# A change to a kernel

A Trainium2 kernel in Tile. Each change is traced through the code before it is run; then its result is given, and at the end why.

## The inputs

From the reference program:

~~~python
D_MODEL = 1024
BATCH = 1
SEQ = 256
DEPTH = 2
A_PAIRS = ((128, 1), (512, 4), (2048, 16))
A_GROUPS = len(A_PAIRS)
A_HEADS = 4
A_HEAD_DIM = 128
A_GROUP_WIDTH = A_HEADS * A_HEAD_DIM
A_QKV_WIDTH = A_GROUPS * A_GROUP_WIDTH
A_OUT = A_GROUP_WIDTH
A_BLOCK = 128
ROPE_THETA = 500000.0
ROT_DIM = A_HEAD_DIM // 4
B_HEAD_DIM = 128
B_HEADS = D_MODEL // B_HEAD_DIM
B_WIDTH = B_HEADS * B_HEAD_DIM
CONV_K = 4
CHUNK = 64
IN_WIDTHS = (A_QKV_WIDTH, A_QKV_WIDTH, A_QKV_WIDTH,
             3 * B_WIDTH,
             B_WIDTH,
             B_HEADS,
             B_HEADS,
             D_MODEL, D_MODEL)
N_IN = int(sum(IN_WIDTHS))
IN_SPLITS = [int(s) for s in np.cumsum(IN_WIDTHS)[:-1]]
D_FF = 2816
N_EXPERTS = 8
TOP_K = 2
D_EXPERT = 3584
N_DENSE = (DEPTH + 1) // 2
N_MOE = DEPTH // 2
DN_ALPHA = (2 * DEPTH) ** 0.25
DN_BETA = (8 * DEPTH) ** -0.25
LN_EPS = 1e-5
RMS_EPS = 1e-6
kernel_name = "hybrid_dilated_attn_gated_deltanet_moe_deepnorm"
~~~

The reference program's inputs, by name, type and shape:

~~~text
x: float32 [1, 256, 1024]
positions: int32 [1, 256]
w_in: float32 [2, 1024, 10768]
conv_w: float32 [2, 4, 3072]
a_log: float32 [2, 8]
dt_bias: float32 [2, 8]
dn_norm_w: float32 [2, 128]
w_branch_a: float32 [2, 512, 1024]
w_branch_b: float32 [2, 1024, 1024]
w_out: float32 [2, 1024, 1024]
ln1_g: float32 [2, 1024]
ln1_b: float32 [2, 1024]
ffn_w_gate: float32 [1, 1024, 2816]
ffn_w_up: float32 [1, 1024, 2816]
ffn_w_down: float32 [1, 2816, 1024]
router_w: float32 [1, 1024, 8]
moe_w_gate: float32 [1, 8, 1024, 3584]
moe_w_up: float32 [1, 8, 1024, 3584]
moe_w_down: float32 [1, 8, 3584, 1024]
ln2_g: float32 [2, 1024]
ln2_b: float32 [2, 1024]
~~~

## The kernel

This version passes the check below. Parts that the changes do not touch are left out, as marked.

~~~python
import math
from contextlib import ExitStack
import numpy as np
import concourse.bass as bass
import concourse.tile as tile
from concourse import mybir
F32 = mybir.dt.float32
F32R = mybir.dt.float32r
BF16 = mybir.dt.bfloat16
I32 = mybir.dt.int32
U32 = mybir.dt.uint32
AF = mybir.ActivationFunctionType
OP = mybir.AluOpType
AX = mybir.AxisListType
PSUM = bass.MemoryType.PSUM
P = 128
D = 1024
S = 256
DEPTH = 2
ALPHA = (2 * DEPTH) ** 0.25
LN_EPS = 1e-5
RMS_EPS = 1e-6
D_FF = 2816
NE = 8
D_EXP = 3584
RANKS = (0, 1, 5, 2, 6, 3, 7, 4)
NARROW = (1, 2, 3, 4)
NEG = -1.0e30
C_QB, C_Z, C_BA, C_GA, C_GB = 4608, 7680, 8704, 8720, 9744
INV_FREQ = (500000.0 ** (-np.arange(0, 32, 2, dtype=np.float64) / 32)).astype(np.float32)
def f32(ap):
    return ap.bitcast(F32)
def hlf(tiles):
    def f(k, t):
        x = tiles[k // 2][:, k % 2]
        return x[:, t * P:(t + 1) * P], x[:, S + t * P:S + (t + 1) * P]
    return f
def trunk_blocks():
    for l in range(DEPTH):
        def sq(key, c0, n=512):
            for kg in range(2):
                yield key + (kg,), "w_in", l, 4 * kg, 4, c0, n
# ... lines 43 to 56 left out
        for kg in range(2):
            for f in range(2):
                yield ("wo", l, f, kg), "w_out", l, 4 * kg, 4, f * 512, 512
        if l % 2 == 0:
            for c in range(6):
                n = min(512, D_FF - c * 512)
                for nm, w in (("fg", "ffn_w_gate"), ("fu", "ffn_w_up")):
                    for kg in range(2):
                        yield (nm, c, kg), w, 0, 4 * kg, 4, c * 512, n
            for kg in range(6):
                for f in range(2):
                    yield ("fd", kg, f), "ffn_w_down", 0, 4 * kg, min(4, 22 - kg * 4), f * 512, 512
def moe_pieces(nm, c, j):
    first = 12 * c + {"mg": 0, "mu": 4, "md": 8}[nm] + 2 * j
    return first, first + 1
def lay_out(inputs):
    def piece(w, r0, c0, n):
        return w[..., r0 * P:(r0 + 2) * P, c0:c0 + n].reshape(w.shape[:-2] + (2, P, n)).swapaxes(-3, -2).reshape(
            w.shape[:-2] + (P, 2 * n))
    blocks = [(w, l, r0 + h, c0, n) for _, w, l, r0, kb, c0, n in trunk_blocks() for h in range(0, kb, 2)]
    trunk = np.zeros((len(blocks), P, 1024), np.float32)
    for i, (w, l, r0, c0, n) in enumerate(blocks):
        trunk[i, :, :2 * n] = piece(inputs[w][l], r0, c0, n)
    moe = np.empty((NE, 84, P, 1024), np.float32)
    for c in range(7):
        for j in range(2):
            for h in range(2):
                for nm, w in (("mg", "moe_w_gate"), ("mu", "moe_w_up")):
                    moe[:, moe_pieces(nm, c, j)[h]] = piece(inputs[w][0], 4 * j + 2 * h, 512 * c, 512)
                moe[:, moe_pieces("md", c, j)[h]] = piece(inputs["moe_w_down"][0], 4 * c + 2 * h, 512 * j, 512)
    return {"trunk": trunk, "moe": moe}
class Stream:
    def __init__(self, k, raw, spl):
        self.k, self.raw_cap, self.spl_cap = k, raw, spl
        self.subs = []
        self.key = {}
        self.raw = {}
        self.split = {}
        self.n_dma = 0
        self.n_split = 0
        self.retired = 0
        self.done_subs = set()
        self.share = False
    def caps(self, raw, spl):
        self.raw_cap, self.spl_cap = raw, spl
    def add(self, key, srcs, n, plain=False):
        first = len(self.subs)
        self.subs += [(src, n, plain) for src in srcs]
        self.key[key] = list(range(first, len(self.subs)))
    def dma_to(self, i):
        while self.n_dma <= min(i, len(self.subs) - 1):
            src, n, _ = self.subs[self.n_dma]
            if callable(src):
                src = src()
            t = self.k.k4([P, 2, 512], name="raw")
            self.k.nc.sync.dma_start(t[:, :, :n], src[:, :2 * n].rearrange("p (k n) -> p k n", k=2))
            self.raw[self.n_dma] = t
            self.n_dma += 1
    def advance(self, need=0):
        k, nc = self.k, self.k.nc
        top = min(max(self.retired + self.spl_cap - 1, need), len(self.subs) - 1)
        while self.n_split <= top:
            i = self.n_split
            _, n, plain = self.subs[i]
            self.dma_to(i)
            raw = self.raw.pop(i)
            if plain:
                self.split[i] = (raw, None, 2, n)
                self.n_split += 1
                self.dma_to(self.n_split + self.raw_cap - 1)
                continue
            hi = k.k4([P, 2, 512], F32R, name="whi")
            lo = k.k4([P, 2, 512], F32R, name="wlo")
            share = self.share
            k.last_act = nc.scalar.copy(hi[:, :, :n], raw[:, :, :n])
            for r, a, b in [(raw[:, j:j + 1], j, j + 1) for j in range(2)] if share else [(raw, 0, 2)]:
                ins = (nc.gpsimd if share and a else nc.vector).tensor_tensor(lo[:, a:b, :n], r[:, :, :n],
                                                                              f32(hi)[:, a:b, :n], op=OP.subtract)
                if not (share and a):
                    k.last_dve = ins
            self.split[i] = (hi, lo, 2, n)
            self.n_split += 1
            self.dma_to(self.n_split + self.raw_cap - 1)
        self.dma_to(self.n_split + self.raw_cap - 1)
    def use(self, s):
        self.advance(s)
        return self.split[s]
    def retire(self, s):
        self.done_subs.add(s)
        del self.split[s]
        while self.retired in self.done_subs:
            self.done_subs.discard(self.retired)
            self.retired += 1
class Kern:
    def __init__(self, tc, A, out):
        self.tc, self.nc, self.A, self.out = tc, tc.nc, A, out
        self.chains = []
        self.fronts = []
        self.flags = set()
        self.unit = 0
    def add_chain(self, gen, name, gap=2, front=False):
        c = [gen, name, -100, gap]
        if front:
            self.fronts.append(c)
        else:
            self.chains.append(c)
    def step_chain(self, c):
        try:
            r = next(c[0])
        except StopIteration:
            (self.fronts if c in self.fronts else self.chains).remove(c)
            self.flags.add(c[1])
            return True
        if r is not None:
            return False
        c[2] = self.unit
        return True
    def tick(self, n=3):
        self.unit += 1
        ran = 0
        for c in list(self.fronts):
            if self.step_chain(c):
                break
        for c in list(self.chains):
            if ran >= n:
                break
            if self.unit - c[2] < c[3]:
                continue
            if self.step_chain(c):
                ran += 1
    def finish(self, names):
        guard = 0
        while not all(n in self.flags for n in names):
            self.unit += 1
            for c in list(self.fronts) + list(self.chains):
                self.step_chain(c)
            guard += 1
            assert guard < 10000, (names, [c[1] for c in self.chains])
    def run(self, gen, n=3):
        for _ in gen:
            self.tick(n)
    def traced(self):
        return self.nc.cur_bb.bb.instructions
    def as_written(self, first):
        last = {}
        for n, ins in enumerate(self.traced()):
            if ins.engine not in (mybir.EngineType.PE, mybir.EngineType.DVE, mybir.EngineType.Activation) or n < first:
                continue
            if ins.engine in last:
                self.tc.add_manual_dep(ins, last[ins.engine].name, mybir.DependencyInfo(
                    mybir.DependencyClass.NoSync, mybir.DependencyReason.DATA), reason="as written")
            last[ins.engine] = ins
    def k4(self, shape, dt=F32, name="k4"):
        return self.sp.tile(shape, dt, name=name, tag="k4", bufs=self.n4)
    def k2(self, shape, dt=F32, name="k2"):
        return self.sp.tile(shape, dt, name=name, tag="k2", bufs=self.n2)
    def xa(self, shape, name):
        return self.mp.tile(shape, F32, name=name, tag="xa", bufs=2)
    def acc(self, name="acc"):
        return self.pp.tile([P, 512], F32, name=name, tag="acc", bufs=4)
    def bg(self, name="bg"):
        return self.pp.tile([P, 512], F32, name=name, tag="bg", bufs=4)
    def small(self, shape, name, bufs=1, dt=F32):
        return self.mp.tile(shape, dt, name=name, tag=name, bufs=bufs)
    def transpose_hl(self, src_blocks, dst, k0, t):
        nc = self.nc
        n = len(src_blocks)
        ps = self.bg("tp")
        for j, b in enumerate(src_blocks):
            nc.tensor.transpose(ps[:, j * P:(j + 1) * P], b, self.ident)
        for j in range(0, n, 2):
            v = ps[:, j * P:(j + 2) * P].rearrange("p (k c) -> p k c", c=P)
            d = dst[(k0 + j) // 2]
            hi = d[:, :, t * P:(t + 1) * P]
            self.last_act = nc.scalar.copy(hi, v)
            self.last_dve = nc.vector.tensor_tensor(d[:, :, S + t * P:S + (t + 1) * P], v, f32(hi), op=OP.subtract)
    def hl(self, kb, name):
        return [self.k4([P, 2, 512], F32R, name=name) for _ in range(kb // 2)]
    def constants(self):
        nc, A = self.nc, self.A
        cp = self.cp
        jp = cp.tile([P, P], I32, name="jp")
        nc.gpsimd.iota(jp, pattern=[[1, P]], base=0, channel_multiplier=-1)
        self.ident = cp.tile([P, P], F32, name="ident")
        nc.vector.tensor_scalar(self.ident, jp[:, :P], 0.0, None, op0=OP.is_equal)
        self.ones = cp.tile([P, P], F32, name="ones")
        nc.vector.memset(self.ones, 1.0)
        self.jp = jp
    def constants2(self):
        nc = self.nc
        cp = self.cp
        jp = self.jp
        self.triU = cp.tile([P, P], F32, name="triU")
        nc.vector.tensor_scalar(self.triU, jp[:, :P], 0.0, None, op0=OP.is_ge)
        self.triS = cp.tile([P, P], BF16, name="triS")
        nc.vector.tensor_scalar(self.triS, jp[:, :P], 0.0, None, op0=OP.is_gt)
        self.ones16 = cp.tile([P, P], BF16, name="ones16")
        nc.vector.memset(self.ones16, 1.0)
        self.mbD = cp.tile([P, P], F32, name="mbD")
        nc.vector.tensor_scalar(self.mbD, jp[:, :P], 0.0, NEG, op0=OP.is_lt, op1=OP.mult)
        self.mhalf = cp.tile([P, 16], F32, name="mhalf")
        nc.vector.memset(self.mhalf, -0.5)
    def masks(self):
        nc = self.nc
        cp = self.cp
        di = self.k2([P, S], I32, name="di")
        nc.gpsimd.iota(di, pattern=[[-1, S]], base=P, channel_multiplier=1)
        self.amask = []
        ok = self.k2([P, 2, S], F32, name="mk_ok")
        mi = self.k2([P, S], I32, name="mk_i")
        for g, dil in enumerate((1, 4, 16)):
            m = cp.tile([P, S], BF16, name=f"am{g}")
            nc.vector.tensor_scalar(ok[:, 0], di, 0.0, None, op0=OP.is_lt)
            if dil == 1:
                nc.vector.tensor_scalar(ok[:, 1], di, 128.0, None, op0=OP.is_gt)
            else:
                nc.vector.tensor_scalar(mi, di, dil - 1, None, op0=OP.bitwise_and)
                nc.vector.tensor_scalar(ok[:, 1], mi, 0.0, None, op0=OP.is_gt)
            nc.vector.tensor_tensor(ok[:, 0], ok[:, 0], ok[:, 1], op=OP.add)
            nc.vector.tensor_scalar(m, ok[:, 0], 0.0, NEG, op0=OP.is_gt, op1=OP.mult)
            self.amask.append(m)
            yield
        pi = self.k2([P, 2, P], I32, name="mk_p")
        nc.gpsimd.iota(pi[:, 0], pattern=[[0, P]], base=0, channel_multiplier=1)
        nc.gpsimd.iota(pi[:, 1], pattern=[[1, P]], base=0, channel_multiplier=0)
# ... lines 282 to 288 left out
        self.lmask = cp.tile([P, P], BF16, name="lm")
# ... lines 290 to 295 left out
    def rope_tables(self):
# ... lines 297 to 321 left out
        self.cos2 = self.cp.tile([P, 2, 2, 16], F32, name="cos2")
        self.sin2 = self.cp.tile([P, 2, 2, 16], F32, name="sin2")
# ... lines 324 to 327 left out
    def behind(self, *ins):
        es = ExitStack()
        for i in ins:
            es.enter_context(self.tc.issue_after(i.ins))
        return es
    def x_parts(self, t):
        for h in range(2):
            with self.behind(*([self.last_act, self.last_dve] if h or t else [])):
                self.transpose_hl([self.x[t][:, (h * 4 + k) * P:(h * 4 + k + 1) * P] for k in range(4)], self.xhl, h * 4, t)
    def x_late(self):
        for _ in range(2):
            yield
        with self.behind(self.last_pe):
            self.x_parts(1)
    def start_up(self):
        with self.behind(self.last_act, self.last_dve):
            self.prep_layer_small(self.L)
        yield
        with self.behind(self.last_act, self.last_dve):
            self.rope_tables()
        for _ in self.masks():
            yield
    def plan(self):
        W, A = self.W, self.A
# ... lines 352 to 356 left out
        def piece(r, j):
            if r == 0:
                return A["moe"][0, j]
            def src():
                if r not in self.reg:
                    self.reg[r] = self.nc.values_load(self.eidi[0:1, r:r + 1], engines=(mybir.EngineType.SP,), min_val=0,
                                                      max_val=NE - 1)
                return A["moe"][bass.ds(self.reg[r], 1), j].rearrange("o p n -> (o p) n")
            return src
        def add(nm, r, c, j):
            W.add((nm, r, c, j), [piece(r, i) for i in moe_pieces(nm, c, j)], 512, nm == "md" and self.plain(r))
        for i, r in enumerate(RANKS):
            for c in range(7):
# ... lines 370 to 378 left out
    def plain(self, r):
        return r not in NARROW
    def gemm(self, keys, accs, x, first=True, last=True, tiles=(0, 1)):
        nc, W = self.nc, self.W
        subs = [(s, k0) for key, k0 in keys for k0, s in zip(range(k0, 99, 2), W.key[key])]
        for i, (s, k0) in enumerate(subs):
            hi, lo, kb, n = W.use(s)
            for kk in range(kb):
                st = first and i == 0 and kk == 0
                en = last and i == len(subs) - 1 and kk == kb - 1
                for t in tiles:
                    xh, xl = x(k0 + kk, t)
                    o = accs[t][:, :n]
                    nc.tensor.matmul(o, lhsT=xh, rhs=hi[:, kk, :n], start=st, stop=False)
                    nc.tensor.matmul(o, lhsT=xh, rhs=lo[:, kk, :n], start=False, stop=False)
                    nc.tensor.matmul(o, lhsT=xl, rhs=hi[:, kk, :n], start=False, stop=en)
                if kk == kb - 1:
                    W.retire(s)
                yield
    def gemm_hold(self, groups, accs, x, first=True):
# ... lines 399 to 401 left out
        for t in range(2):
            for s, j, k0 in order:
                hi, lo, kb, n = W.use(s)
                for kk in range(kb):
                    st = first and (s, k0) == subs[j][0] and kk == 0
                    en = (s, k0) == subs[j][-1] and kk == kb - 1
                    xh, xl = x(k0 + kk, t)
                    o = accs[t][j][:, :n]
                    nc.tensor.matmul(o, lhsT=xh, rhs=hi[:, kk, :n], start=st, stop=False)
                    nc.tensor.matmul(o, lhsT=xh, rhs=lo[:, kk, :n], start=False, stop=False)
                    self.last_pe = nc.tensor.matmul(o, lhsT=xl, rhs=hi[:, kk, :n], start=False, stop=en)
                if t == 1:
                    W.retire(s)
                yield
            yield t
    def hold(self, groups, accs, x, done, first=True):
        for r in self.gemm_hold(groups, accs, x, first):
            if r is None:
                self.tick()
            else:
                done(r)
    def load_layer_small(self, l, q):
        nc, A = self.nc, self.A
        L = {}
# ... lines 426 to 430 left out
        def bc(v, n):
            return bass.AP(tensor=v.tensor, offset=v.offset, ap=[[0, P], [1, n]])
# ... lines 433 to 438 left out
    def prep_layer_small(self, L):
        nc = self.nc
        L["w16p"] = self.narrow_parts(L["w16"], 16)
        ps = self.bg("cwT")
        nc.tensor.transpose(ps[:, :96], L["cw"], self.ident[:96, :96])
        L["cwT"] = self.small([P, 96], "cwT", 1)
        nc.scalar.copy(L["cwT"], ps[:, :96])
        nc.scalar.activation(L["al"][:, 0], L["al"][:, 0], AF.Exp)
# ... lines 447 to 463 left out
    def narrow_parts(self, w, n):
        nc = self.nc
        p = self.small([P, 8, 2 * n], f"wn{n}", 1, F32R)
        nc.scalar.copy(p[:, :, :n], w)
        nc.vector.tensor_tensor(p[:, :, n:], w, f32(p)[:, :, :n], op=OP.subtract)
        return p
    def beta_decay(self, L):
        nc = self.nc
        yield from self.wait(("start",))
        ba = self.small([P, 2, 16], "ba2", 1)
        for t in range(2):
            o = yield from self.narrow(L["w16p"], 16, "ba", t)
            nc.vector.tensor_copy(ba[:, t], o)
            yield
        beta = self.small([P, 2, 8], "beta", 1)
        nc.scalar.activation(beta, ba[:, :, :8], AF.Tanh, scale=0.5)
        nc.vector.tensor_scalar(beta, beta, 0.5, 0.5, op0=OP.mult, op1=OP.add)
        x = self.small([P, 2, 8], "sp_x", 1)
        bc = lambda a: a[:, None, :].to_broadcast([P, 2, 8])
        nc.vector.tensor_tensor(x, ba[:, :, 8:], bc(L["al"][:, 1]), op=OP.add)
        u = self.small([P, 2, 8], "sp_u", 1)
        nc.vector.scalar_tensor_tensor(u, x, -1.0, x, op0=OP.mult, op1=OP.min)
        nc.scalar.activation(u, u, AF.Exp)
        q = self.small([P, 2, 8], "sp_q", 1)
        nc.vector.tensor_scalar(q, u, 2.0, None, op0=OP.add)
        nc.vector.reciprocal(q, q)
        nc.vector.tensor_tensor(u, u, q, op=OP.mult)
        nc.vector.tensor_tensor(q, u, u, op=OP.mult)
        s = self.small([P, 2, 8], "sp_s", 1)
        nc.vector.tensor_scalar(s, q, 2.0 / 17, 2.0 / 15, op0=OP.mult, op1=OP.add)
        for c in (13, 11, 9, 7, 5, 3, 1):
            nc.vector.tensor_tensor(s, s, q, op=OP.mult)
            nc.vector.tensor_scalar(s, s, 2.0 / c, None, op0=OP.add)
        nc.vector.tensor_tensor(s, s, u, op=OP.mult)
        nc.vector.scalar_tensor_tensor(x, x, 0.0, s, op0=OP.max, op1=OP.add)
        g = self.small([P, 2, 8], "g", 1)
        nc.vector.scalar_tensor_tensor(g, x, -1.0, bc(L["al"][:, 0]), op0=OP.mult, op1=OP.mult)
        yield from self.lag(8)
        ps = self.bg("G")
        gf = g.rearrange("p t h -> p (t h)")
        nc.tensor.matmul(ps[:, 0:16], lhsT=self.triU, rhs=gf, start=True, stop=True)
        nc.tensor.matmul(ps[:, 16:32], lhsT=self.ones, rhs=gf, start=True, stop=True)
        G = self.small([P, 2, 8], "G", 1)
        nc.vector.tensor_copy(G, ps[:, 0:16].rearrange("p (t h) -> p t h", t=2))
        ex = self.small([P, 2, 8], "eG", 1)
        et = self.small([P, 2, 8], "eT", 1)
        nc.vector.tensor_tensor(et, ps[:, 16:32].rearrange("p (t h) -> p t h", t=2), G, op=OP.subtract)
        nc.scalar.activation(et, et, AF.Exp)
        nc.scalar.activation(ex, G, AF.Exp, scale=1.0)
        nc.vector.tensor_scalar(ex, ex, -1.0, None, op0=OP.mult)
        L.update(beta=beta, G=G, neG=ex, eT=et)
    def qb_gemm(self, l, half, part, L):
# ... lines 516 to 518 left out
        for s, k0 in subs:
            hi, lo, kb, n = W.use(s)
            for kk in range(2):
                k = k0 + kk
                for b in range(4):
                    o = a[b // 2][:, (b % 2) * S:(b % 2 + 1) * S]
                    w = slice(b * P, (b + 1) * P)
                    nc.tensor.matmul(o, lhsT=hi[:, kk, w], rhs=self.xhl[k // 2][:, k % 2, :S],
                                     start=(k == 0 and b % 2 == 0), stop=False,
                                     skip_group_check=True)
                    nc.tensor.matmul(o, lhsT=hi[:, kk, w], rhs=self.xhl[k // 2][:, k % 2, S:], start=False, stop=False,
                                     skip_group_check=True)
                    nc.tensor.matmul(o, lhsT=lo[:, kk, w], rhs=self.xhl[k // 2][:, k % 2, :S], start=False, stop=(k == 7),
                                     skip_group_check=True)
                if kk == 1:
# ... lines 534 to 543 left out
    def conv(self, L, half, part, b, cv):
# ... lines 545 to 547 left out
        y = self.mp.tile([P, S], F32, name="cy", tag="cy", bufs=3)
        th = self.mp.tile([P, S], F32, name="cth", tag="cth", bufs=3)
# ... lines 550 to 561 left out
    def wait(self, *names):
        while not all(n in self.flags for n in names):
            yield "wait"
    def stats(self, l, L, half):
        nc = self.nc
        yield from self.wait(*[("conv", l, half, p, b) for p in range(2) for b in range(4)], ("bd", l))
        H = [P, 4, P]
# ... lines 569 to 598 left out
    def pin(self, f, *a, **kw):
        return self.tc.keep_in_program_order(f(*a, **kw))
# ... lines 601 to 604 left out
        def blocks(t, h):
            return bass.AP(tensor=t.tensor, offset=t.offset + h * P, ap=[[n * 4 * P + n, P // n], [4 * P, n], [1, n]])
# ... lines 607 to 641 left out
    def delta(self, l, L, half, c):
# ... lines 643 to 648 left out
        H = [P, 4, P]
# ... lines 650 to 669 left out
        LT = self.k2(H, name="LT")
        AT = self.k2(H, name="AT")
# ... lines 672 to 688 left out
        E = self.k2(H, name="E")
# ... lines 690 to 767 left out
        for h in range(4):
            o = ps[:, h * P:(h + 1) * P]
            nc.tensor.matmul(o, lhsT=AT[:, h], rhs=vw[:, h], start=True, stop=(c == 0))
            if c == 1:
                nc.tensor.matmul(o, lhsT=qE[:, h], rhs=Sst[:, h], start=False, stop=True)
        ot = self.k2(H, name="ot")
        nc.scalar.copy(ot, v4(ps))
# ... lines 775 to 795 left out
    def at_gemm(self, l, g, part, L):
        nc = self.nc
        a = [self.acc("at0"), self.acc("at1")]
        x = self.k4([P, 2, 512], name="qkv"[part] + "n")
        keys = [(("at", l, g, part, kg), 4 * kg) for kg in range(2)]
        if (g, part) == (0, 0):
            for r in self.gemm_hold([keys], {t: [a[t]] for t in range(2)}, hlf(self.xhl)):
                if r is not None:
                    nc.scalar.copy(x[:, r], a[r])
                yield
        else:
            yield from self.gemm(keys, a, hlf(self.xhl))
            for t in range(2):
                nc.scalar.copy(x[:, t], a[t])
        L["at", g, part] = x
        if part < 2:
            self.add_chain(self.rope(x, L, l, g, part), ("rope", l, g, part), 2)
        else:
            self.flags.add(("v", l, g))
        if part == 0:
            self.add_chain(self.attention(l, L, g), ("attn", l, g), 2)
        yield
    def rope(self, x, L, l, g, part):
# ... lines 819 to 821 left out
        for t in range(2):
            xr = x[:, t].rearrange("p (h d) -> p h d", h=4)[:, :, :32].rearrange("p h (j i) -> p h j i", j=2)
            a = self.mp.tile(A4, F32, name="ra", tag="ra", bufs=2)
            b = self.mp.tile(A4, F32, name="rb", tag="rb", bufs=2)
# ... lines 826 to 841 left out
    def attention(self, l, L, g):
# ... lines 843 to 848 left out
        O = self.k4([P, 2, 512], name="O")
        pr = []
        for t in range(2):
            K = P * (t + 1)
# ... lines 853 to 893 left out
    def combine(self, l, L):
        nc = self.nc
        M = self.small([P, 2, 4], "cM", 1)
# ... lines 897 to 911 left out
        H = [P, 4, P]
        for t in range(2):
            for g in range(3):
                o = L["O", g][:, t].rearrange("p (h i) -> p h i", h=4)
                nc.vector.tensor_tensor(o, o, w[:, g, t][:, :, None].to_broadcast(H), op=OP.mult)
            yield
            y = L["O", 0][:, t]
            nc.gpsimd.tensor_tensor(y, y, L["O", 1][:, t], op=OP.add)
            nc.gpsimd.tensor_tensor(y, y, L["O", 2][:, t], op=OP.add)
            yield
            if t == 0:
                self.aT = self.hl(4, "aT")
            self.transpose_hl([y[:, k * P:(k + 1) * P] for k in range(4)], self.aT, 0, t)
            yield
    def nat(self, keys, x):
        a = [self.acc("n0"), self.acc("n1")]
        yield from self.gemm(keys, a, x)
        return a
    def z_gemm(self, l, f, L):
        nc = self.nc
        a = yield from self.nat([(("z", l, f, kg), 4 * kg) for kg in range(2)], hlf(self.xhl))
        for t in range(2):
            if f == 0:
                L["zw", t] = self.k4([P, D], name="zw")
            th = self.k2([P, 512], name="zt")
            nc.scalar.activation(th, a[t], AF.Tanh, scale=0.5)
            zs = L["zw", t][:, f * 512:(f + 1) * 512]
            nc.vector.scalar_tensor_tensor(zs, th, 1.0, a[t], op0=OP.add, op1=OP.mult)
            z4 = zs.rearrange("p (h i) -> p h i", h=4)
            nc.gpsimd.tensor_tensor(z4, z4, L["nw"][:, None, :].to_broadcast([P, 4, P]), op=OP.mult)
            self.flags.add(("z", l, f, t))
        yield
    def gate_gemm(self, l, nm, f, L):
        nc = self.nc
        a = yield from self.nat([((nm, l, f, kg), 4 * kg) for kg in range(2)], hlf(self.xhl))
        for t in range(2):
            if f == 0:
                L[nm, t] = self.k4([P, D], name=nm)
            nc.scalar.activation(L[nm, t][:, f * 512:(f + 1) * 512], a[t], AF.Tanh, scale=0.5)
        yield
    def branch(self, l, f, L):
        nc = self.nc
        fs = slice(f * 512, (f + 1) * 512)
        aa = yield from self.nat([(("ba", l, f, 0), 0)], hlf(self.aT))
        for t in range(2):
            ga = L["ga", t][:, fs]
            nc.vector.scalar_tensor_tensor(ga, ga, 1.0, aa[t], op0=OP.add, op1=OP.mult)
        yield
        ab = [self.acc("b0"), self.acc("b1")]
        keys = [(("bb", l, f, kg), 4 * kg) for kg in range(2)]
        yield from self.gemm(keys, ab, hlf(self.bT[0] + self.bT[1]))
        for t in range(2):
            ga, gb = L["ga", t][:, fs], L["gb", t][:, fs]
            nc.vector.scalar_tensor_tensor(gb, gb, 1.0, ab[t], op0=OP.add, op1=OP.mult)
            nc.vector.tensor_tensor(ga, ga, gb, op=OP.add)
            self.add_chain(self.merge_t(L, f, t), ("mrg", l, f, t), 1, front=True)
        yield
    def merge_t(self, L, f, t):
        yield "later"
        if t == 0:
            self.mT += self.hl(4, "mT")
        self.transpose_hl([L["ga", t][:, (f * 4 + k) * P:(f * 4 + k + 1) * P] for k in range(4)], self.mT, f * 4, t)
    def norm_stats(self, t, eps):
        nc = self.nc
        x = self.x[t]
        st = self.small([P, 2, 6], "bnst", 2)
        for h in range(2):
            nc.vector.bn_stats(st[:, h], x[:, h * 512:(h + 1) * 512])
        mv = self.small([P, 4], "bnmv", 2)
        nc.vector.bn_aggr(mv[:, 0:2], st)
        nc.vector.tensor_scalar(mv[:, 2:3], mv[:, 1:2], eps, None, op0=OP.add)
        nc.gpsimd.tensor_tensor(mv[:, 3:4], mv[:, 2:3], self.mhalf[:, 0:1], op=OP.pow)
        return mv
    def layer_norm(self, t, eps, g, b, dst):
        nc = self.nc
        x = self.x[t]
        mv = self.norm_stats(t, eps)
        for h in range(2):
            s = slice(h * 512, (h + 1) * 512)
            nc.vector.scalar_tensor_tensor(x[:, s], x[:, s], mv[:, 0:1], g[:, s], op0=OP.subtract, op1=OP.mult)
            nc.vector.scalar_tensor_tensor(x[:, s], x[:, s], mv[:, 3:4], b[:, s], op0=OP.mult, op1=OP.add)
            self.transpose_hl([x[:, (h * 4 + k) * P:(h * 4 + k + 1) * P] for k in range(4)], dst, h * 4, t)
    def ln_params(self, which, l, q):
        out = []
        for s in "gb":
            t = self.k4([P, D], name="ln" + s)
            v = self.A[f"ln{which}_{s}"][l]
            q.dma_start(t, bass.AP(tensor=v.tensor, offset=v.offset, ap=[[0, P], [1, D]]))
            out.append(t)
        return out
    def layer(self, l):
        nc = self.nc
        L = self.L
        if l:
            self.prep_layer_small(L)
        for half in range(2):
            for c in range(2):
                L["kq", half, c] = self.k4([P, 4, 2, P], name="kq")
        if l == 0:
            self.add_chain(self.x_late(), ("x",), 1)
        self.run(self.at_gemm(l, 0, 0, L))
        if l == 0:
            self.add_chain(self.start_up(), ("start",), 3)
        self.W.caps(*self.CAP_MID)
        self.add_chain(self.beta_decay(L), ("bd", l), 2)
        for half in range(2):
            L["vT", half] = self.k4([P, 4, S], name="vT")
            for part in range(3):
                self.W.share = True
                self.run(self.qb_gemm(l, half, part, L))
                self.W.share = False
            self.add_chain(self.stats(l, L, half), ("stats", l, half), 2)
            for c in range(2):
                self.add_chain(self.delta(l, L, half, c), ("delta", l, half, c), 2)
            self.add_chain(self.diagonal(l, L, half), ("diag", l, half), 2)
        for g in range(3):
            for part in range(1 if g == 0 else 0, 3):
                self.run(self.at_gemm(l, g, part, L))
            if g == 0:
                for f in range(2):
                    self.run(self.z_gemm(l, f, L))
        for nm in ("ga", "gb"):
            for f in range(2):
                self.run(self.gate_gemm(l, nm, f, L))
        self.finish([("attn", l, 2)])
        self.finish([("delta", l, h, c) for h in range(2) for c in range(2)])
        self.mT = []
        for f in range(2):
            self.run(self.branch(l, f, L))
        if l:
            self.as_written(0)
        g1, b1 = self.ln_params(1, l, nc.gpsimd)
        self.x = self.load_x(l)
        self.W.caps(*(self.CAP_WO1 if l else self.CAP_WO))
        wa = {t: [self.acc("wo"), self.acc("wo")] for t in range(2)}
        self.finish([("mrg", l, f, t) for f in range(2) for t in range(2)])
        def done(t):
            if l and t == 0:
                self.W.caps(*self.CAP_MOE0)
            for f in range(2):
                xs = self.x[t][:, f * 512:(f + 1) * 512]
                nc.vector.scalar_tensor_tensor(xs, xs, 2.0 * ALPHA, wa[t][f], op0=OP.mult, op1=OP.add)
            self.layer_norm(t, 4 * LN_EPS, g1, b1, self.xhl)
        self.W.share = bool(l)
        self.hold([[(("wo", l, f, kg), 4 * kg) for kg in range(2)] for f in range(2)], wa, hlf(self.mT), done)
    def ffn(self):
        nc = self.nc
        self.L = self.load_layer_small(1, nc.gpsimd)
        hT = []
        xk = hlf(self.xhl)
        for c in range(6):
            n = min(512, D_FF - 512 * c)
            kb = n // P
            ht = self.hl(kb, "hT")
            hT += ht
            kg_ = [[((nm, c, kg), 4 * kg) for kg in range(2)] for nm in ("fg", "fu")]
            gs = [self.k2([P, 512], name="fgs") for _ in range(2)]
            def up(t, au):
                nc.vector.tensor_tensor(gs[t][:, :n], gs[t][:, :n], au[:, :n], op=OP.mult)
                self.add_chain(self.ffn_t(gs[t], ht, t), ("ffn", c, t), 1, front=True)
            if c == 0:
                a = {t: [self.acc("fg"), self.acc("fu")] for t in range(2)}
                def done(t):
                    nc.scalar.activation(gs[t][:, :n], a[t][0][:, :n], AF.Silu)
                    up(t, a[t][1])
                self.hold(kg_, a, xk, done)
                self.W.caps(*self.CAP_FFN)
            else:
                ag = [self.acc("fg0"), self.acc("fg1")]
                self.run(self.gemm(kg_[0], ag, xk))
                for t in range(2):
                    nc.scalar.activation(gs[t][:, :n], ag[t][:, :n], AF.Silu)
                au = [self.acc("fu0"), self.acc("fu1")]
                self.run(self.gemm(kg_[1], au, xk))
                for t in range(2):
                    up(t, au[t])
        acc = {t: [self.acc("fd"), self.acc("fd")] for t in range(2)}
        g2, b2 = self.ln_params(2, 0, nc.gpsimd)
        hk = hlf(hT)
        for kg in range(4):
            self.finish([("ffn", kg, t) for t in range(2)])
            for f in range(2):
                self.run(self.gemm([(("fd", kg, f), 4 * kg)], {t: acc[t][f] for t in range(2)}, hk, first=(kg == 0),
                                   last=False))
        self.finish([("ffn", kg, t) for kg in (4, 5) for t in range(2)])
        self.W.caps(*self.CAP_FD)
        def done(t):
            for f in range(2):
                xs = self.x[t][:, f * 512:(f + 1) * 512]
                nc.vector.scalar_tensor_tensor(xs, xs, ALPHA, acc[t][f], op0=OP.mult, op1=OP.add)
            self.layer_norm(t, LN_EPS, g2, b2, self.xhl)
            nc.gpsimd.dma_start(self.xd[t * P:(t + 1) * P, :], self.x[t])
        self.hold([[(("fd", kg, f), 4 * kg) for kg in (4, 5)] for f in range(2)], acc, hk, done, first=False)
    def ffn_t(self, g, ht, t):
        nc = self.nc
        yield "later"
        n = 2 * len(ht)
        ps = self.bg("tp")
        for j in range(n):
            nc.tensor.transpose(ps[:, j * P:(j + 1) * P], g[:, j * P:(j + 1) * P], self.ident)
        for j in range(len(ht)):
            v = ps[:, j * S:(j + 1) * S].rearrange("p (k c) -> p k c", c=P)
            hi = ht[j][:, :, t * P:(t + 1) * P]
            nc.scalar.copy(hi, v)
            nc.vector.tensor_tensor(ht[j][:, :, S + t * P:S + (t + 1) * P], v, f32(hi), op=OP.subtract)
    def route(self):
# ... lines 1118 to 1123 left out
        self.ioP = cp.tile([P, P], F32, name="ioP")
        nc.gpsimd.iota(self.ioP, pattern=[[1, P]], base=0, channel_multiplier=0, allow_small_or_imprecise_dtypes=True)
        self.ioL = cp.tile([P, 2, 64], F32, name="ioL")
# ... lines 1127 to 1151 left out
        nc.tensor.matmul(ps[:, 0:8], lhsT=self.triS, rhs=sel[:, 0], start=True, stop=True)
        nc.tensor.matmul(ps[:, 8:16], lhsT=self.ones16, rhs=sel[:, 0], start=True, stop=False)
        nc.tensor.matmul(ps[:, 8:16], lhsT=self.triS, rhs=sel[:, 1], start=False, stop=True)
        rk = self.small([P, 2, 8], "rk")
        nc.vector.scalar_tensor_tensor(rk, ps[:, :16].rearrange("p (t e) -> p t e", t=2), 1.0, sel, op0=OP.add, op1=OP.mult)
# ... lines 1157 to 1187 left out
        def by_rank(dst, v):
            nc.vector.tensor_tensor(m8[:, 0], rank, col(v), op=OP.mult)
            nc.vector.tensor_reduce(dst, m8[:, 0], axis=AX.X, op=OP.add)
# ... lines 1191 to 1215 left out
    def place(self, i):
        nc = self.nc
        self.Pt[i] = Pt = self.k2([P, 2, 2, P], F32R, name="Pt")
        for r in RANKS[max(2 * i - 1, 0):2 * i + 1]:
            for t in range(2):
                nar = r in NARROW
                nc.vector.tensor_scalar(Pt[:, t, 0 if nar else 1], self.ioL if nar else self.ioP, self.rk[:, t, r:r + 1],
                                        None, op0=OP.is_equal)
    def gather(self, i):
# ... lines 1225 to 1236 left out
        for d in range(8):
# ... lines 1238 to 1249 left out
            if wide:
                nc.scalar.copy(xw[d // 4][:, d % 4].rearrange("p (j c) -> p j c", j=2), v[:, :, n - P:])
            self.taken = False
            yield
    def slots(self, r):
# ... lines 1255 to 1257 left out
        if i:
            yield from self.wait(("gather", i))
        if r != RANKS[0] and r != RANKS[1]:
            yield from self.wait(*[("scat", RANKS[RANKS.index(r) - 2], f) for f in range(2)])
        yield from self.take()
# ... lines 1263 to 1269 left out
        PT = self.mp.tile([P, S], F32R, name="PT", tag="PT", bufs=2)
# ... lines 1271 to 1273 left out
        self.PT[r] = (PT, gs)
        self.taken = False
        yield
    def lag(self, n=None):
        for _ in range(self.LAG if n is None else n):
            yield "later"
    def take(self):
        while self.taken:
            yield "wait"
        self.taken = True
# ... lines 1284 to 1287 left out
        def folded(a, dst):
            if not nar:
                return a
            nc.scalar.copy(dst[:64], a[64:])
            nc.vector.tensor_tensor(dst[:64], dst[:64], a[:64], op=OP.add)
            return dst[:64]
# ... lines 1294 to 1320 left out
            self.ht[key] = ht = self.k2([P, 4, P], name="htp")
            nc.scalar.copy(ht, v)
            return
        ht = self.k2([P, 4, P], F32R, name="htn")
        nc.scalar.copy(ht[:, :, :m], v)
        nc.vector.tensor_tensor(ht[:, :, m:], v, f32(ht)[:, :, :m], op=OP.subtract)
        self.ht[key] = ht
    def scatter(self, e, f, oe):
        nc = self.nc
        PT, gs = self.PT[e]
        yield from self.lag()
        hi = self.k2([P, 512], F32R, name="oh")
        lo = self.k2([P, 512], F32R, name="ol")
        nc.scalar.activation(hi, oe, AF.Copy, scale=gs)
        nc.vector.scalar_tensor_tensor(lo, oe, gs, f32(hi), op0=OP.mult, op1=OP.subtract)
        self.flags.add(("oh", e, f))
        yield
        for t in range(2):
            yield from self.take()
            ps = self.bg("sc")
            nc.tensor.matmul(ps, lhsT=PT[:, t * P:(t + 1) * P], rhs=hi, start=True, stop=False)
            nc.tensor.matmul(ps, lhsT=PT[:, t * P:(t + 1) * P], rhs=lo, start=False, stop=True)
            yield from self.lag()
            ys = self.x[t][:, f * 512:(f + 1) * 512]
            nc.vector.tensor_tensor(ys, ys, ps, op=OP.add)
            self.taken = False
            yield
    def down(self, r, c, fs=(0, 1)):
        if c == 0:
            i = RANKS.index(r)
            if i and fs[0] == 0:
                self.finish([("oh", RANKS[i - 1], f) for f in range(2)])
            if fs[0] == 0:
                self.oe = {}
            for f in fs:
                self.oe[f] = self.bg("oe")
        self.finish([("ht", r, c)])
        ht = self.ht[r, c]
        for f in fs:
            keys, ends = [(("md", r, c, f), 0)], dict(first=(c == 0), last=(c == 6))
            if r in NARROW:
                yield from self.packed(keys, self.oe[f], lambda k: ht[:, k], **ends)
            else:
                yield from self.unsplit(keys, self.oe[f], lambda k: ht[:, k], **ends)
            if c == 6:
                self.add_chain(self.scatter(r, f, self.oe[f]), ("scat", r, f), 1)
    def packed(self, keys, o, x, first=True, last=True):
        nc, W = self.nc, self.W
        subs = [(s, k0) for key, k0 in keys for k0, s in zip(range(k0, 99, 2), W.key[key])]
        for i, (s, k0) in enumerate(subs):
            hi, lo, kb, n = W.use(s)
            for kk in range(kb):
                end = i == len(subs) - 1 and kk == kb - 1
                nc.tensor.matmul(o, lhsT=x(k0 + kk), rhs=hi[:, kk], start=first and i == 0 and kk == 0, stop=False)
                nc.tensor.matmul(o, lhsT=x(k0 + kk), rhs=lo[:, kk], start=False, stop=last and end)
                if kk == kb - 1:
                    W.retire(s)
                yield
    def unsplit(self, keys, o, x, first=True, last=True):
        nc, W = self.nc, self.W
        subs = [(s, k0) for key, k0 in keys for k0, s in zip(range(k0, 99, 2), W.key[key])]
        for i, (s, k0) in enumerate(subs):
            w, _, kb, n = W.use(s)
            for kk in range(kb):
                end = i == len(subs) - 1 and kk == kb - 1
                nc.tensor.matmul(o, lhsT=x(k0 + kk), rhs=w[:, kk], start=first and i == 0 and kk == 0, stop=last and end)
                if kk == kb - 1:
                    W.retire(s)
                yield
    def expert(self, r, c, nm):
        a = self.acc(nm)
        keys = [((nm, r, c, kg), 4 * kg) for kg in range(2)]
        x = self.xe[r]
        if r in NARROW:
            yield from self.packed(keys, a, lambda k: x[:, k])
        else:
            yield from self.gemm(keys, {0: a}, lambda k, t: (x[k // 4][:, k % 4, :P], x[k // 4][:, k % 4, P:]), tiles=(0,))
        return a
    def dense(self):
        nc = self.nc
        xk = hlf(self.xhl)
        keys = [[((nm, 0, 0, kg), 4 * kg) for kg in range(2)] for nm in ("mg", "mu")]
        g = [self.k2([P, 512], name="mgd") for _ in range(2)]
        a = {t: [self.acc("mg")] for t in range(2)}
        def done(t):
            nc.scalar.activation(g[t], a[t][0], AF.Tanh, scale=0.5)
            nc.vector.scalar_tensor_tensor(g[t], g[t], 1.0, a[t][0], op0=OP.add, op1=OP.mult)
        self.hold(keys[:1], a, xk, done)
        self.W.share = False
        self.W.caps(*self.CAP_MOE)
        b = [self.acc("mu") for _ in range(2)]
        self.run(self.gemm(keys[1], b, xk))
        for t in range(2):
            nc.vector.scalar_tensor_tensor(g[t], g[t], 0.5, b[t], op0=OP.mult, op1=OP.mult)
        self.finish([("route",)])
        self.add_chain(self.hidden_t(g, (0, 0)), ("ht", 0, 0), 1, front=True)
    def moe(self):
        nc = self.nc
        self.Pt, self.xe, self.PT, self.ht = {}, {}, {}, {}
        self.taken = False
        self.add_chain(self.route(), ("route",), 1)
        self.dense()
        first = len(self.traced())
        for i, r in enumerate(RANKS):
            self.add_chain(self.slots(r), ("slots", r), 1)
            for c in range(0 if i else 1, 7):
                if i % 2 == 0 and c == 2 and i < NE - 1:
                    self.add_chain(self.gather(i // 2 + 1), ("gather", i // 2 + 1), 1)
                if c == 0 and i % 2 == 1:
                    self.finish([("gather", i // 2 + 1)])
                res = {}
                def go(nm):
                    res[nm] = yield from self.expert(r, c, nm)
                self.run(go("mg"))
                self.add_chain(self.hidden(res, (r, c)), ("ht", r, c), 1, front=True)
                self.run(go("mu"))
                if i:
                    self.run(self.down(RANKS[i - 1], c))
        for f in range(2):
            for c in range(7):
                self.run(self.down(RANKS[-1], c, (f,)))
        self.finish([("scat", r, f) for r in range(NE) for f in range(2)])
        self.as_written(first)
        self.overflow()
        g2, b2 = self.ln_params(2, 1, nc.sync)
        self.last_norm(g2, b2)
    def last_norm(self, g, b):
        nc = self.nc
        mv = [self.norm_stats(t, LN_EPS) for t in range(2)]
        for t in range(2):
            x = self.x[t]
            nb = self.small([P, 1], "nb", 2)
            nc.vector.scalar_tensor_tensor(nb, mv[t][:, 0:1], -1.0, mv[t][:, 3:4], op0=OP.mult, op1=OP.mult)
            for h in range(2):
                s = slice(h * 512, (h + 1) * 512)
                nc.scalar.activation(x[:, s], x[:, s], AF.Identity, bias=nb, scale=mv[t][:, 3:4])
                nc.vector.tensor_tensor(x[:, s], x[:, s], g[:, s], op=OP.mult)
                (nc.vector if h else nc.gpsimd).tensor_tensor(x[:, s], x[:, s], b[:, s], op=OP.add)
                nc.sync.dma_start(self.out[0, t * P:(t + 1) * P, s], x[:, s])
    def overflow(self):
        tc, nc, A = self.tc, self.nc, self.A
        n = nc.values_load(self.cnti[0:1, 0:1], min_val=0, max_val=S)
        rk = self.small([P, 2, 8], "rk2")
        gt = self.small([P, 2, 8], "gt2")
        tm = self.small([P, 2, 2, 8], "rt2")
        nc.vector.tensor_tensor(rk, self.rk0, self.cap[:, None, :].to_broadcast([P, 2, 8]), op=OP.subtract)
        nc.vector.tensor_copy(gt, self.gt0)
        with tc.If(n > 0):
            with tc.For_i(0, NE, 1) as e:
                def load(nm, c, half):
                    ts = [self.k4([P, 2, 512], name="raw") for _ in range(2)]
                    for j, t in zip(moe_pieces(nm, c, half), ts):
                        nc.sync.dma_start(t, A["moe"][bass.ds(e, 1), j].rearrange("o p (k n) -> p (o k) n", k=2))
                    return ts
                p2 = self.k4([P, 2, P], name="p2")
                for t in range(2):
                    nc.vector.tensor_scalar(p2[:, t], self.ioP, rk[:, t, 0:1], None, op0=OP.is_equal)
                ps = self.bg("PT")
                for t in range(2):
                    nc.tensor.transpose(ps[:, t * P:(t + 1) * P], p2[:, t], self.ident)
                for t in range(2):
                    nc.tensor.matmul(ps[:, S:S + 1], lhsT=p2[:, t], rhs=gt[:, t, 0:1], start=(t == 0), stop=(t == 1))
                pt = self.k4([P, S + 1], name="pt2")
                nc.vector.tensor_copy(pt, ps[:, :S + 1])
                xe = self.k4([P, 8, P], name="xe2")
                for d in range(8):
                    ps = self.bg("xe")
                    for j in range(2):
                        for t in range(2):
                            nc.tensor.matmul(ps[:, :P], lhsT=f32(self.xn[j][t])[:, d * P:(d + 1) * P], rhs=p2[:, t],
                                             start=(j == 0 and t == 0), stop=(j == 1 and t == 1))
                    nc.vector.tensor_copy(xe[:, d], ps[:, :P])
                oe = [self.bg("oe"), self.bg("oe")]
                for c in range(7):
                    a = {}
                    for nm in ("mg", "mu"):
                        a[nm] = self.acc(nm)
                        for kg in range(2):
                            wt = load(nm, c, kg)
                            for kk in range(4):
                                k = 4 * kg + kk
                                nc.tensor.matmul(a[nm], lhsT=xe[:, k], rhs=wt[kk // 2][:, kk % 2], start=(k == 0), stop=(k == 7))
                    g = self.k2([P, 512], name="mgs")
                    nc.scalar.activation(g, a["mg"], AF.Silu)
                    nc.vector.tensor_tensor(g, g, a["mu"], op=OP.mult)
                    ps = self.bg("ht")
                    for j in range(4):
                        nc.tensor.transpose(ps[:, j * P:(j + 1) * P], g[:, j * P:(j + 1) * P], self.ident)
                    ht = self.k2([P, 4, P], name="ht2")
                    nc.scalar.copy(ht, ps.rearrange("p (k c) -> p k c", c=P))
                    for f in range(2):
                        wt = load("md", c, f)
                        for kk in range(4):
                            nc.tensor.matmul(oe[f], lhsT=ht[:, kk], rhs=wt[kk // 2][:, kk % 2], start=(c == 0 and kk == 0),
                                             stop=(c == 6 and kk == 3))
                for f in range(2):
                    o = self.k2([P, 512], name="o2")
                    nc.vector.tensor_scalar(o, oe[f], pt[:, S:S + 1], None, op0=OP.mult)
                    for t in range(2):
                        ps = self.bg("sc")
                        nc.tensor.matmul(ps, lhsT=pt[:, t * P:(t + 1) * P], rhs=o, start=True, stop=True)
# ... lines 1522 to 1526 left out
    def load_x(self, l):
        x = [self.xa([P, D], f"x{t}") for t in range(2)]
        for t in range(2):
            src = self.A["x"][0] if l == 0 else self.xd
            self.nc.gpsimd.dma_start(x[t], src[t * P:(t + 1) * P, :])
        return x
    def build(self):
# ... lines 1534 to 1544 left out
        with ExitStack() as es:
            self.cp = es.enter_context(tc.tile_pool(name="consts", bufs=1))
            self.mp = es.enter_context(tc.tile_pool(name="misc", bufs=1))
            self.pp = es.enter_context(tc.tile_pool(name="psum", bufs=1, space=PSUM))
            xd = es.enter_context(tc.tile_pool(name="xd", bufs=1, space=bass.MemoryType.DRAM))
            self.xd = xd.tile([S, D], F32, name="xd")
            hc = [(h, c) for h in range(2) for c in range(2)]
            self.lx = {k: xd.tile([P, 4 * P], F32, name=f"lx{k[0]}{k[1]}") for k in hc}
            self.dx = {k: xd.tile([P, 4 * P], F32, name=f"dx{k[0]}{k[1]}") for k in hc}
            self.sp = es.enter_context(tc.tile_pool(name="slots", bufs=1))
# ... lines 1555 to 1576 left out
_INS = ["x", "positions", "conv_w", "a_log", "dt_bias", "dn_norm_w", "ln1_g", "ln1_b", "router_w", "ln2_g", "ln2_b"]
def kernel(**inputs):
    import concourse.bacc as bacc
    from concourse.bass_utils import run_bass_kernel_spmd
    nc = bacc.Bacc("TRN2", target_bir_lowering=False, num_devices=1)
    arrays, aps = {}, {}
    inputs = {name: np.asarray(a) for name, a in inputs.items()}
    inputs["w_ba"] = inputs["w_in"][:, :, C_BA:C_BA + 16]
    inputs.update(lay_out(inputs))
    for name in _INS + ["w_ba", "trunk", "moe"]:
        a = np.ascontiguousarray(inputs[name])
        arrays["in_" + name] = a
        aps[name] = nc.dram_tensor("in_" + name, a.shape, mybir.dt.from_np(a.dtype), kind="ExternalInput").ap()
    out = nc.dram_tensor("out_x", (1, S, D), F32, kind="ExternalOutput").ap()
# ... lines 1591 to 1595 left out
~~~

## The check

Each version is built for the chip and then run in the instruction-level simulator with its race detector on. The run must end, and the outputs must be finite and agree with the reference within bounds. A version can fail by a data race, a semaphore race, a deadlock, NaN or inf, wrong values, a read of memory that it has not written, or a refusal by the build. The simulator fills memory that was never written with NaN and refuses most reads of bytes that still belong to an earlier tile. Tile gives a tile its slot at its first write; tiles of one tag take their slots in the order in which the code first writes them, while other ready work may be reordered; a deadlock over slots is found when the kernel is built.

## Change 1, to the kernel above

~~~diff
--- before.py
+++ after.py
@@ -154,6 +154,7 @@
         self.fronts = []
         self.flags = set()
         self.unit = 0
+        self.even = False
     def add_chain(self, gen, name, gap=2, front=False):
         c = [gen, name, -100, gap]
         if front:
@@ -177,8 +178,10 @@
         for c in list(self.fronts):
             if self.step_chain(c):
                 break
+        if self.unit % 2 and self.even:
+            return
         for c in list(self.chains):
-            if ran >= n:
+            if ran >= n + self.even:
                 break
             if self.unit - c[2] < c[3]:
                 continue
@@ -1012,6 +1015,7 @@
         self.run(self.at_gemm(l, 0, 0, L))
         if l == 0:
             self.add_chain(self.start_up(), ("start",), 3)
+            self.even = True
         self.W.caps(*self.CAP_MID)
         self.add_chain(self.beta_decay(L), ("bd", l), 2)
         for half in range(2):
@@ -1418,6 +1422,7 @@
         nc = self.nc
         self.Pt, self.xe, self.PT, self.ht = {}, {}, {}, {}
         self.taken = False
+        self.even = False
         self.add_chain(self.route(), ("route",), 1)
         self.dense()
         first = len(self.traced())
~~~

### Trace

1. The diff, in order. Hunk 1 adds `self.even = False` in `Kern.__init__`. Hunk 2 returns from `tick` after the fronts on odd units while `even` holds, and raises the chain limit to `n + self.even`. Hunk 3 sets `even` in layer 0 after `at_gemm(l, 0, 0, L)`. Hunk 4 clears it at the start of `moe`. No shape, tag, bank or index is edited; only the order in which chain steps are traced changes.

2. Arithmetic of the new tick. `n` is 3 and `True` adds as 1, so an even unit steps at most 4 chains and an odd unit none. Over two units a gap-2 chain steps at most once, as before. The old ceiling over two units was 6 steps, now 4. A gap-1 chain steps every 2 units, a gap-3 chain every 4. `unit` and `even` exist before any tick, so no attribute is missing.

3. Could `xhl` for t=1 be read before it is written? `x_late` is added with gap 1 before the first gemm and needs three steps: two bare yields, then `x_parts(1)`. `gemm_hold` on 2 keys of 2 sub-blocks yields four times for t=0, then `yield t`, so three ticks pass first. `even` is still False there. That order is unaltered.

4. Does anything read small parameters before `start_up` prepares them? `start_up` has stamp -100 and steps on the first even unit, at latest the second tick of the first `qb_gemm`. That generator makes eight contraction steps before its convolutions have complete sums, so `prep_layer_small` has been traced and `L["cwT"]` exists. `beta_decay` opens with `yield from self.wait(("start",))`, and the flag is set only when `start_up` ends. The guard in `rope` lies in lines left out; however, its first step could already fall in the tick before `start_up` was added.

5. Delays. A "later" from `lag(8)` returns not None, so it consumes no quota, but it is polled only on even units: 8 becomes about 16 units. `start_up` stretches from 3 to 4 units a step. `stats` waits on `("bd", l)` and so begins later. Flags carry these dependencies, so values do not depend on the delay.

6. Can the main code overtake a chain? Before `branch`, `finish([("attn", l, 2)])` and the finish over four deltas step every chain whatever the parity. `mrg` and `ffn` are fronts, served ahead of the early return, and are finished too. In layer 1, `even` is still True; the same finishes stand. Fresh layer flags include `l`.

7. Slots are the serious question. `as_written(0)` binds PE, DVE and Activation to traced order, so a tile whose slot is freed by a later instruction of the same queue would deadlock. For `bg`, with 4 slots: the first four eligible chains of the list step on each even unit, and the same ones can step on the next even unit. Formerly up to six different gap-2 chains could advance between two steps of one chain. Concurrency among gap-2 chains therefore shrinks rather than grows, which eases `bg` and `k2`.

8. `cy` and `cth` have 3 slots and four convolution blocks per part. Would four steps in one tick open a fourth tile? With gap 2, the old schedule ran blocks 1–3 on one unit and block 4 on the next, before block 1 returned; the new order is again 1, 2, 3, 4, 1. Were their gap 1 and they not fronts, the old limit of three would have protected three slots and the new one would not. The `add_chain` call and the yields of `conv` are left out, so this remains open.

9. `k4`: slower chains let `at_gemm` allocate ahead. After the `qb` phase there are eight `at_gemm` runs, two `z` and four gate runs, about 17 ticks each, near 240 ticks and 480 available steps. Tiles such as `"qn"`, `O` and the stream's `whi` stay live longer if more than four chains are ready. `n4` and most of `attention` are left out, so the peak cannot be formed.

10. MoE: `self.even = False` precedes `route`, so `take`, `gather` and `scatter` run at the old rate. Values there are governed by the same flags and finishes.

11. Weighing: numerics and first writes hold on the printed lines; every cross-chain read traced meets a flag or finish. The riskiest consequence is slot lifetime under `as_written(0)`; for shared `bg` slots it is relieved by the limit of four chains per two units. The likelier forecast is a pass, with a build-time slot deadlock on `k4` or `cy` as the alternative.

Verdict before the run: it passes the check (chance of passing: 62 in 100).

### Result

The version passed the check. It also gave the right result on a Trainium2 chip.

## Why change 1 passed

A near version read memory that it had not written, or went out of bounds:

~~~text
RuntimeError: Attempt to read data for sbuf tensor xhl_102 (id: 17) accessed memory that's uninitialized
~~~

From that version to this one:

~~~diff
--- before.py
+++ after.py
@@ -155,5 +155,5 @@
         self.flags = set()
         self.unit = 0
-        self.even = True
+        self.even = False
     def add_chain(self, gen, name, gap=2, front=False):
         c = [gen, name, -100, gap]
@@ -1016,4 +1016,5 @@
         if l == 0:
             self.add_chain(self.start_up(), ("start",), 3)
+            self.even = True
         self.W.caps(*self.CAP_MID)
         self.add_chain(self.beta_decay(L), ("bd", l), 2)
~~~

The place that could break is the first read of `self.xhl` for t=1. Tile orders accesses as the code traces them, so the write must be traced before the read. `x_late` is a gap-1 chain: two bare yields, then `self.x_parts(1)` on its third step. `gemm_hold` yields four times for t=0, then does `yield t`; `at_gemm` passes each on, so five ticks run before the first t=1 matmul. `run` traces each generator step before its tick.

This version starts with `self.even = False`, so `x_late` steps at units 1, 2 and 3 (the counter starts at 0), two ticks early enough. `self.even = True` comes only after that `at_gemm`.

The near version sets it in `__init__`. Then `if self.unit % 2 and self.even: return` drops units 1, 3 and 5; `x_late` steps at 2, 4 and 6. The first t=1 matmul is traced after unit 5, so it reads half-tiles with no writer yet. The message names `xhl_102` but not the instruction; that matmul as the reader is likely. The rule comes from the code; the message confirms the tensor.

The trace in hindsight. Step 3 decided it: the third step of `x_late` comes before the t=1 reads, and the flag is still False there. Five ticks, not only the three it needed, precede those reads.

Step 9 is false: "about 17 ticks each, near 240 ticks and 480 available steps". `gemm` yields once per `kk` with both tiles inside: 4 sub-blocks times 2, plus the final yield, is 9 ticks. The 14 runs give 126 ticks, 63 even units and at most 252 steps.

Steps 7, 8 and 9 rested on left-out lines (`conv`, `attention`, the pool sizes). The pass settles their doubts: no slot deadlock on `cy`, `k4` or `bg`. Step 11 ranked slot lifetime above the `xhl` order. Its claim that "every cross-chain read traced meets a flag or finish" is false: the t=1 read of `xhl` in step 3 is kept in order by the tick count alone, as the near version shows.

To carry over. When a change throttles or re-phases a scheduler that interleaves traced code, count for each chain that no flag or `finish` guards the ticks until its write against the ticks until the main code's first read, from the moment the throttle is switched on.
